# A change to a kernel

A Trainium2 kernel in raw Bass. Each change is traced through the code before it is run; then its result is given, and at the end why.

## The inputs

From the reference program:

~~~python
D_MODEL = 1024
BATCH = 1
SEQ = 512
DEPTH = 2
DEC_BATCH = 1
DEC_SEQ = 64
PAST_LEN = 128
CHUNK = 64
N_PAR_LAYERS = (DEPTH + 1) // 2
N_GM_LAYERS = DEPTH // 2
POOL_WINDOWS = (2, 4, 8, 16)
POOL_GROUPS = 4
POOL_GROUP_DIM = D_MODEL // 8
POOL_WIDTH = POOL_GROUPS * POOL_GROUP_DIM
POOL_STATE = max(POOL_WINDOWS) - 1
N_HEADS = 8
HEAD_DIM = D_MODEL // 16
N_KV_HEADS = 4
Q_PER_KV = N_HEADS // N_KV_HEADS
ATT_WIDTH = N_HEADS * HEAD_DIM
N_IDX_HEADS = 8
IDX_DIM = 64
TOPK_MAX = 256
Q_BLOCK = 128
ROPE_THETA = 500000.0
MIX_WIDTH = POOL_WIDTH + ATT_WIDTH
GM_CHUNK = 128
GM_HALF = D_MODEL
GM_GROUPS = 8
GM_GROUP_DIM = GM_HALF // GM_GROUPS
N_EXPERT_GROUPS = 4
EXPERTS_PER_GROUP = 8
N_EXPERTS = N_EXPERT_GROUPS * EXPERTS_PER_GROUP
TOPK_IN_GROUP = 2
D_EXPERT = D_MODEL // 4
MOE_BLOCK = 128
RMS_EPS = 1e-6
LN_EPS = 1e-5
kernel_name = "hybrid_pool_dsa_gmlp_hmoe_stream_step"
~~~

The reference program's inputs, by name, type and shape:

~~~text
x_prompt: float32 [1, 512, 1024]
x_sample: float32 [1, 64, 1024]
cache_k: float32 [1, 1, 128, 4, 64]
cache_v: float32 [1, 1, 128, 4, 64]
cache_idx_k: float32 [1, 1, 128, 64]
state_pool: float32 [1, 1, 15, 512]
norm_mix: float32 [2, 1024]
norm_ffn: float32 [2, 1024]
norm_final: float32 [1024]
par_w_in: float32 [1, 1024, 2120]
par_pool_w: float32 [1, 4, 128, 128]
par_pool_scale: float32 [1, 512]
par_w_out: float32 [1, 1024, 1024]
gm_w_in: float32 [1, 1024, 2048]
gm_ln_g: float32 [1, 1024]
gm_ln_b: float32 [1, 1024]
gm_ws: float32 [1, 8, 128, 128]
gm_bs: float32 [1, 8, 128]
gm_w_out: float32 [1, 1024, 1024]
moe_router_group: float32 [2, 1024, 4]
moe_router_expert: float32 [2, 1024, 32]
moe_w_gate: float32 [2, 32, 1024, 256]
moe_w_up: float32 [2, 32, 1024, 256]
moe_w_down: float32 [2, 32, 256, 1024]
~~~

## The kernel

This version passes the check below. Parts that the changes do not touch are left out, as marked.

~~~python
from contextlib import ExitStack
import numpy as np
import concourse.bass as bass
from concourse import mybir
F32 = mybir.dt.float32
F32R = mybir.dt.float32r
BF16 = mybir.dt.bfloat16
I32 = mybir.dt.int32
U32 = mybir.dt.uint32
ALU = mybir.AluOpType
ACT = mybir.ActivationFunctionType
AX = mybir.AxisListType
P = 128
D = 1024
C = D // P
# ... lines 16 to 18 left out
ROWS = [P] * (TP // P) + [TS]
T0 = [P * j for j in range(len(ROWS))]
NT = len(ROWS)
# ... lines 22 to 29 left out
NE, EG, NGRP = 32, 8, 4
FE = 256
BLK = 64
PAIRS = NE * BLK // P
MAIN = NE * BLK
NOV = 18
NPB = PAIRS + 1 + NOV // 2 + 1
STEPS = PAIRS + 1
# ... lines 38 to 40 left out
OVB = (NE + 2) * BLK
BIG = 1.0 * 2 ** 14
OOB = 1 << 15
# ... lines 44 to 52 left out
ROUND = 1.5 * 2.0 ** 29
CON = {}
_at = 0
for _name, _w in [("ident", P), ("cos", NT * 8), ("sin", NT * 8), ("tri", P), ("upper", P), ("ones", P),
                  ("iota", P), ("egrp", NE), ("base", NE), ("pick", NE), ("over", NE), ("iotak", NE), ("kept", NE), ("rcnt", NG * 16),
                  ("parts", 4 * NT)]:
# ... lines 59 to 61 left out
def constants():
# ... lines 63 to 78 left out
    put("iota", r)
    put("egrp", e // EG)
    put("base", e * BLK)
    put("pick", np.where(e < 6, -2.0, 0.01 * (e // 2)))
    put("over", (NE + e % 2 - 1) * BLK - e * BLK + BIG)
# ... lines 84 to 86 left out
    parts = np.zeros((P, 2, NT, 2), np.float32)
    for j in range(NT):
        for k in range(2):
            parts[:, 0, j, k], parts[:, 1, j, k] = 2 * T0[j] - OOB, 2 * r + k
    put("parts", parts.reshape(P, -1))
    return con
def build(nc, a, out):
    es = ExitStack()
    with es:
        sb = lambda name, shape, dt=F32: es.enter_context(nc.sbuf_tensor(name, shape, dt))
        sem = lambda name: es.enter_context(nc.semaphore(name))
        ps = [es.enter_context(nc.psum_tensor(f"bank{i}", [P, 512], F32)) for i in range(8)]
# ... lines 99 to 113 left out
        cbf = sb("cbf", [P, 2, P], BF16)
# ... lines 115 to 118 left out
        tab = sb("tab", [P, NPB, 2], I32)
        m8 = sb("m8", [P, 8])
        gates = sb("gates", [P, NT, 2])
        gix = sb("gix", [P, 2], I32)
        six = sb("six", [P, 2], I32)
        order_ = sb("order", [P, NE], I32)
        ovf = sb("ovf", [P, NOV + 2], I32)
        def c_(name, n=None):
            lo, hi = CON[name]
            v = con[:, lo:hi]
            return v.rearrange("p (a b) -> p a b", a=n) if n else v
        ident, cos, sin = c_("ident"), c_("cos", NT), c_("sin", NT)
# ... lines 131 to 142 left out
        assert at[0] <= 8192
# ... lines 144 to 150 left out
        assert at[0] <= 24576
# ... lines 152 to 179 left out
        xT = mid[:, 2048:4096].rearrange("p (b c n) -> p b c n", b=2, c=C)
# ... lines 181 to 185 left out
        hTf = ring[:, 0:C * T].rearrange("p (c t) -> p c t", c=C)
        rounded = lambda name, shape, at: nc.alloc_sbuf_tensor_at(name, shape, F32R, offset=at)
        hTl = rounded("hT_low", [P, C, T], ring_at)
        hTh = rounded("hT_high", [P, C, T], hT_at)
        dwl = rounded("dw_low", [P, 2, C, 512], dw_at)
        high = [rounded(f"dw_high{i}", [P, C, 512], ring_at + 4 * lo) for i, lo in enumerate((4608, 8704))] * 3
        gTh = rounded("gated_high", [P, C, T], ring_at + 4 * 12800)
        gTl = rounded("gated_low", [P, C, T], ring_at + 4 * 17408)
        rq = mid[:, 2048:6144]
        rat = [0]
        def rcut(n, k=None):
# ... lines 197 to 214 stand in the diff
        most = rcut(2).unsqueeze(2)
        ret = rcut(2 * PAIRS).rearrange("p (h i) -> p h i", h=2)
        exc = rcut(NE)
        dlt = rcut(NE)
        slt = rcut(NT * NE, NT)
        slo = [rcut(NT * NE, NT) for _ in range(2)]
        slf = rcut(NT * 2, NT)
# ... lines 222 to 230 stand in the diff
        slhi = rcut(2 * 2 * NT).bitcast(I32).rearrange("p (h a) -> p h a", h=2)
        lim = lem[:, 0, 0:NE]
        mine, moved = lem[:, 1, 0:PAIRS], lem[:, 1, PAIRS:2 * PAIRS]
        now, had, gap = lem[:, 2, 0:1], lem[:, 2, 1:2], lem[:, 2, 2:3]
        shift, step_ = lem[:, 2, 4:6], lem[:, 3, 0:NE]
        colv = lem[:, 4, 0:PAIRS]
        by_half = lambda w: w.rearrange("p (i h) -> p h i", h=2)
        assert rat[0] <= 4096
        s_con, s_small, s_xl = sem("con_loaded"), sem("small_loaded"), [sem(f"x_loaded{j}") for j in range(NT)]
        s_cache, s_gain, s_wr = sem("cache_loaded"), sem("gain_loaded"), sem("router_loaded")
        s_dw, s_dwf = [sem(f"dense_loaded{b}") for b in range(2)], sem("dense_used")
# ... lines 242 to 260 left out
        s_lz, s_lg, s_m, s_cnt, s_slot = sem("logits_zeroed"), sem("logits"), sem("choices"), sem("counts"), sem("slots")
        s_dc, s_bf = sem("vector_chain"), sem("bf16_consts")
        s_ovf, s_nrm4 = sem("overflow_table"), sem("gate_exp_in")
        s_ge, s_gat = sem("gate_exp"), sem("gates")
        s_tab, s_tabc = sem("slots_inverted"), sem("slot_tab_written")
# ... lines 266 to 270 left out
        s_lg3, s_lgc, s_root4, s_xt1 = (sem("logits_of_three_tiles"), sem("three_tiles_logits_copied"), sem("last_root"),
# ... lines 272 to 281 left out
        s_xt, s_xte, s_gud = sem("x_turned"), sem("xT_copied"), sem("gate_up_done")
# ... lines 283 to 288 left out
        o_wgu, o_wd, o_xg, o_t, o_te, o_gu = ([sem(f"ov_{n}{l}") for l in L2] for n in
                                              ("gate_up_loaded", "down_loaded", "gathered", "turned", "xT", "gate_up"))
# ... lines 291 to 302 left out
        UNIT = {t: n for n, t in enumerate(t for t in tasks if t[0] not in ("turn", "index"))}
# ... lines 304 to 308 left out
        logit_bank = (ps[6], ps[4])
# ... lines 310 to 317 left out
        def _(sp):
# ... lines 319 to 344 left out
            def weights(w, l, e, dst, signal):
                sp.dma_start(dst, a[w][l, bass.ds(e, 1)].rearrange("e (p c) n -> p (e c) n", c=C)).then_inc(signal, 16)
# ... lines 347 to 350 left out
            def downs(l, es_, dst, signal):
                for k in range(2):
                    sp.dma_start(dst[:, k], a["moe_w_down"][l, bass.ds(es_[k], 1)]
                                 .rearrange("e (p c) n -> p (e c) n", c=2)).then_inc(signal, 16)
            def store_rows(n, l, tiles=range(NT)):
                for j in tiles:
                    sp.wait_ge(s_h, NT * n + j + 1)
                    sp.dma_start(h_rows[l][T0[j]:T0[j] + ROWS[j], :], row(n, j)[0:ROWS[j], :]).then_inc(s_hst[j % 2], 16)
            def experts(l):
# ... lines 360 to 382 left out
                npairs = sp.value_load(ovf[0:1, NOV + 1:NOV + 2], min_val=0, max_val=NOV // 2)
                with sp.If(npairs > 0):
                    with sp.Fori(0, npairs) as m:
                        sp.wait_ge(o_d[l], m + 1)
                        es_ = [sp.value_load(ovf[0:1, bass.ds(2 * m + k, 1)], min_val=0, max_val=NE - 1) for k in range(2)]
                        for k, e in enumerate(es_):
                            weights("moe_w_gate", l, e, wgu[0][:, k, 0], o_wga[l])
                        for k, e in enumerate(es_):
                            weights("moe_w_up", l, e, wgu[0][:, k, 1], o_wgu[l])
                        for k, e in enumerate(es_):
# ... lines 393 to 431 left out
            downs(0, (4, 5), wdn[2], s_wd[2])
            sp.wait_ge(s_rope, 2 * NT)
            for o, lo, w in ((2, OK_, 256), (3, OV, 256), (4, OKI, 64)):
                dst = out[o][0, 0] if o == 4 else out[o][0, 0].rearrange("t h d -> t (h d)")
                sp.dma_start(dst.rearrange("(j p) n -> p j n", p=P), R[:, 0:4, lo:lo + w]).then_inc(s_kvo, 16)
                dst = out[o + 4][0, 0] if o == 4 else out[o + 4][0, 0].rearrange("t h d -> t (h d)")
                sp.dma_start(dst, R[0:TS, 4, lo:lo + w]).then_inc(s_kvo, 16)
            store_rows(1, 0, range(0, 3))
            sp.wait_ge(s_pv, NU)
            downs(0, (2, 3), wdn[1], s_wd[1])
            store_rows(1, 0, range(3, 4))
# ... lines 443 to 450 stand in the diff
                sp.wait_ge(s_xg[b], 16)
            third_pair(0, 0)
            load_gain(2)
            experts(0)
            combine(0)
            dense(8)
            for b in range(2):
                sp.dma_start(*((lng, a["gm_ln_g"][0].partition_broadcast(P)) if b else
                               (lnb, a["gm_ln_b"][0].partition_broadcast(P)))).then_inc(s_gml, 16)
            sp.dma_start(wsr, a["gm_ws"][0].rearrange("g t s -> t g s")).then_inc(s_gml, 16)
            load_router(1)
# ... lines 462 to 464 left out
            sp.dma_start(gbT, a["gm_bs"][0].partition_broadcast(P)).then_inc(s_gbt, 16)
            dense(10)
            sp.wait_ge(s_ln, NT)
            sp.dma_start(out[10][0, 0], v[0:TS, 4, :]).then_inc(s_gvo, 16)
            dense(11)
            dense(12)
            gate_ups(1, (0, 1), 0, (0,))
            downs(1, (4, 5), wdn[2], s_wd[2])
            third_pair(1, 1)
            gate_ups(1, (0, 1), 0, (1,))
            store_rows(3, 1, range(0, 3))
# ... lines 476 to 483 stand in the diff
            third_pair(1, 0)
            downs(1, (2, 3), wdn[1], s_wd[1])
            load_gain(4)
            experts(1)
            combine(1)
            for j in range(NT):
                sp.wait_ge(s_h, 4 * NT + j + 1)
                dst = out[0][0, T0[j]:T0[j] + P, :] if j < 4 else out[1][0]
                sp.dma_start(dst, row(4, j)[0:ROWS[j], :]).then_inc(s_hst[j % 2], 16)
            sp.wait_ge(s_hst[0], 16 * 9)
            sp.wait_ge(s_hst[1], 16 * 6)
# ... lines 495 to 497 left out
        def _(pool):
            done = [0]
            def link(ins):
                done[0] += 1
                ins.then_inc(s_pc, 1)
                pool.wait_ge(s_pc, done[0])
# ... lines 504 to 513 left out
            for g in range(NG):
# ... lines 515 to 521 left out
                pool.tensor_tensor(dst[:, XP0:XP0 + 16], src[:, XP0:XP0 + 16], c_("rcnt", NG)[:, g, :], ALU.mult)
# ... lines 523 to 526 left out
            def carry(signal, to, before):
                pool.wait_ge(signal, before)
                pool.tensor_tensor(cell[:, to:to + 1], cell[:, 4:5], cell[:, 5:6], ALU.add).then_inc(signal, 1)
            def gather(l, n, b, signal):
                pool.indirect_dma_start(xg[:, b, :], None, h_rows[l], bass.IndirectOffsetOnAxis(ap=tab[:, n, 0:1], axis=0),
                                        bounds_check=T - 1, oob_is_err=False).then_inc(signal, 16)
            def scatter(l, i, b):
                pool.wait_ge(s_yea, i + 1 + STEPS * l)
                pool.wait_ge(s_yed, i + 1 + STEPS * l)
                pool.indirect_dma_start(y_rows[l], bass.IndirectOffsetOnAxis(ap=tab[:, COLUMN[i], 1:2], axis=0), yb[:, b, :], None,
                                        bounds_check=2 * T - 1, oob_is_err=False).then_inc(s_sc[b], 16)
            def weights_low(q):
                for k in range(2):
                    pool.wait_ge(s_hi, 2 * (q - 7) + k + 1)
                    part = dw[:, q % 2, 4 * k:4 * k + 4, :]
                    pool.tensor_tensor(dwl[:, q % 2, 4 * k:4 * k + 4, :], part, high[q - 7][:, 4 * k:4 * k + 4, :].bitcast(F32),
                                       ALU.subtract).then_inc(s_lo, 1)
            def hT_low(j, written, before):
                pool.wait_ge(written, before + j + 1)
# ... lines 546 to 552 stand in the diff
                pool.wait_ge(s_rt4, 2 * (l + 1))
                for b in range(2):
                    gather(l, b, b, s_xg[b])
                pool.wait_ge(s_tabk, l + 1)
                for i in range(STEPS):
                    b = i % 2
                    if i + 2 <= STEPS:
                        pool.wait_ge(s_xt, i + 1 + STEPS * l)
                        if i + 2 < STEPS:
                            gather(l, COLUMN[i + 2], b, s_xg[b])
                        else:
                            gather(l, STEPS, b, o_xg[l])
                    scatter(l, i, b)
                pool.wait_ge(s_ovf, l + 1)
                npairs = pool.value_load(ovf[0:1, NOV + 1:NOV + 2], min_val=0, max_val=NOV // 2)
                with pool.If(npairs > 0):
# ... lines 569 to 571 left out
                    with pool.Fori(0, npairs) as m:
                        pool.wait_ge(o_t[l], m + 1)
                        carry(o_cry[l], 2 * l + 1, 7 * m + 1)
                        pool.tensor_copy(gix[:, :], tab[:, bass.ds(m + STEPS + 1, 1), :].rearrange("p a v -> p (a v)")).then_inc(o_cry[l], 1)
# ... lines 576 to 580 left out
                        pool.tensor_copy(six[:, :], tab[:, bass.ds(m + STEPS, 1), :].rearrange("p a v -> p (a v)")).then_inc(o_cry[l], 1)
# ... lines 582 to 601 left out
        def _(act):
            def copy(dst, src, scale=1.0):
                return act.activation(dst, src, ACT.Copy, scale=scale)
            def split(q):
# ... lines 606 to 610 left out
                for k in range(2):
                    copy(high[q - 7][:, 4 * k:4 * k + 4, :], dw[:, q % 2, 4 * k:4 * k + 4, :]).then_inc(s_hi, 1)
            def turned(j, dsts, low=None, at=None):
                low = 2 * (j % 2) if low is None else low
                at = T0[j] if at is None else at
                for dst in dsts:
                    for k in range(2):
                        ins = copy(dst[:, 4 * k:4 * k + 4, at:at + ROWS[j]],
                                   ps[low + k][:, :].rearrange("p (c t) -> p c t", c=4)[:, :, 0:ROWS[j]])
                return ins
# ... lines 621 to 629 left out
            def hT_copy(n, j, low=None):
                act.wait_ge(s_tp, TURNS[n] + j + 1)
                if n in (1, 3):
                    turned(j, (hTn,), low, 0).then_inc(s_ht, 1)
                elif n == 2:
                    turned(j, (hTh,), low).then_inc(s_hth, 1)
                    turned(j, (hTf,), low).then_inc(s_ht, 1)
                else:
                    turned(j, (hT,), low).then_inc(s_ht, 1)
            def last_copy(l, hf):
                act.wait_ge(s_rt4, 2 * l + hf + 1)
                copy(hT4[:, 4 * hf:4 * hf + 4, :], ps[hf][:, :].rearrange("p (c t) -> p c t", c=4)[:, :, 0:TS]).then_inc(s_rc4, 1)
            def last_rows(l):
                act.wait_ge(s_root4, l + 1)
                copy(row(2 * l + 1, 4)[0:TS, :], row(2 * l + 1, 4)[0:TS, :], st[0:TS, 18:19]).then_inc(s_h, 1)
# ... lines 645 to 666 left out
            def proj_copy(q, j):
# ... lines 668 to 670 left out
                if ROWS[j] == P:
                    copy(R[:, j, order(q):order(q) + QC], acc[:, 0:QC]).then_inc(s_pev, 1)
                else:
                    h = QC // 2
                    copy(R[0:TS, j, order(q):order(q) + h], acc[0:TS, 0:h])
                    copy(R[0:TS, j, order(q) + h:order(q) + QC], acc[TS:P, 0:h]).then_inc(s_pev, 1)
            def heads_turned(j):
# ... lines 678 to 680 left out
                copy(qT[:, :, T0[j]:T0[j] + ROWS[j]], b0[:, :, 0:ROWS[j]], -SCALE)
                dst = kT[:, :, T0[j]:T0[j] + P] if j < 4 else kTs[:, :, PAST:PAST + TS]
                copy(dst, b1[:, :, 0:ROWS[j]]).then_inc(s_te, 1)
            for task in tasks:
                if task[0] == "proj":
                    proj_copy(task[1], task[2])
                elif task[0] == "pool":
# ... lines 688 to 691 left out
                    if m % 2 == 0:
                        copy(line[:, g, XP0:XP0 + HALF], acc[:, 0:HALF]).then_inc(s_pev, 1)
                    else:
                        copy(line[:, g, XP0 + HALF:XP0 + TP], acc[:, 0:TP - HALF])
                        copy(line[:, g, XS0:LINE], acc[:, TP - HALF:HALF]).then_inc(s_pev, 1)
                elif task[0] == "state":
# ... lines 698 to 700 left out
                    copy(pool_out[task[1]][0:HIST, :], unit_bank(n)[0:HIST, :]).then_inc(s_pev, 1)
                elif task[0] == "map":
# ... lines 703 to 706 left out
                    if g < NG:
                        copy(R[:, 0:4, OQI + P * g:OQI + P * (g + 1)], acc[:, :].rearrange("p (j t) -> p j t", j=4),
                             pscale[:, g:g + 1]).then_inc(s_pev, 1)
                    else:
                        for k in range(NG):
                            ins = copy(heads_in[4][k][:, 0:TS], acc[:, TS * k:TS * (k + 1)], pscale[:, k:k + 1])
                        ins.then_inc(s_pev, 1)
                elif task[0] == "turn":
# ... lines 715 to 721 left out
                    if i == 0:
                        copy(kiTs[:, 0:PAST], b0[:, 0, :])
                        copy(line[:, :, XS0 - HIST:XS0], ps[0][:, 128:192].rearrange("p (g n) -> p g n", g=4)[:, :, 0:HIST])
                        copy(kTs[:, :, 0:PAST], b1).then_inc(s_te, 1)
                    else:
                        j = i - 1
                        copy(qiT[:, :, T0[j]:T0[j] + ROWS[j]], b0[:, :, 0:ROWS[j]])
                        dst = kiT[:, T0[j]:T0[j] + P] if j < 4 else kiTs[:, PAST:PAST + TS]
                        copy(dst, b1[:, 0, 0:ROWS[j]]).then_inc(s_te, 1)
# ... lines 731 to 744 left out
            def probsT(u):
# ... lines 746 to 752 left out
                if b < 4:
                    copy(dst[:, 0:b + 1, :], src[:, 0:b + 1, :]).then_inc(s_pte, 1)
                else:
                    copy(dst[:, 0, 0:TS], src[:, 0, 0:TS])
                    copy(dst[0:TS, 1, 0:TS], src[0:TS, 1, 0:TS]).then_inc(s_pte, 1)
            def heads(g):
                b, k = g // NKV, g % NKV
                act.wait_ge(s_pv, 2 * g + 2)
                copy(heads_in[b][4 + k][:, 0:ROWS[b]], ps[4][:, 0:ROWS[b]]).then_inc(s_oe, 1)
# ... lines 762 to 776 left out
                    if g % 4 == 0:
                        square(1, j, 2 * j + 2)
                    elif g % 4 == 2:
                        hT_copy(1, j, 0)
            act.activation(eps[:, 2:3], eps[:, 0:1], ACT.Sqrt)
            square(1, 3, 8)
            hT_copy(1, 3, 2)
            last_copy(0, 0)
            square(1, 4, 10)
            last_copy(0, 1)
            last_rows(0)
            def experts(l):
# ... lines 789 to 801 stand in the diff
                        act.wait_ge(s_hh, i + STEPS * l)
                    act.activation(sg, ps[2 + b][:, 0:FE], ACT.Silu).then_inc(s_sg, 1)
                    if not last:
                        turned(i + 1, 1 - b, first and b == 0)
                    act.wait_ge(s_dd, i + 1 + STEPS * l)
# ... lines 807 to 814 stand in the diff
                    rest(2 * r, 0, r)
                    rest(2 * r + 1, 1, r)
                rest(STEPS - 1, 0, STEPS // 2, last=True)
                act.wait_ge(s_ovf, l + 1)
                npairs = act.value_load(ovf[0:1, NOV + 1:NOV + 2], min_val=0, max_val=NOV // 2)
                with act.If(npairs > 0):
                    with act.Fori(0, npairs) as m:
                        act.wait_ge(o_t[l], m + 1)
                        for k in range(2):
                            ins = copy(xT[:, 1, 4 * k:4 * k + 4, :], ps[k][:, :].rearrange("p (c t) -> p c t", c=4))
                        ins.then_inc(o_te[l], 1)
                        act.wait_ge(o_gu[l], m + 1)
# ... lines 827 to 829 left out
                        copy(yb[:, 1, 512:1024], ps[7][:, :]).then_inc(o_y[l], 1)
# ... lines 831 to 853 left out
            def gated_high(n):
                act.wait_ge(s_gu, n + 1)
                copy(gTh[:, n, :], ut[:, n % 2, :]).then_inc(s_gth, 1)
# ... lines 857 to 871 left out
        def _(dve):
            done = [0]
            def link(ins):
                done[0] += 1
                ins.then_inc(s_dc, 1)
                dve.wait_ge(s_dc, done[0])
# ... lines 878 to 895 left out
            def last_by_gain(n, hf):
                cols = slice(hf * 512, hf * 512 + 512)
# ... lines 898 to 902 left out
            def norm(n, first):
                first(0)
                dve.wait_ge(s_gain, 16 * (n + 1))
                for j in range(NT):
                    if j + 1 < NT:
                        first(j + 1)
                    norm_tile(n, j)
            def rope(j, lo, nh, dup, dst_n):
# ... lines 911 to 913 left out
                co = cos[0:r, j, :].unsqueeze(1).to_broadcast([r, nh, 8])
                si = sin[0:r, j, :].unsqueeze(1).to_broadcast([r, nh, 8])
# ... lines 916 to 926 left out
            dve.tensor_copy(cbf[:, 0, :], c_("upper"))
            dve.tensor_copy(cbf[:, 1, :], c_("ones")).then_inc(s_bf, 1)
            norm(0, lambda j: None)
            dve.wait_ge(s_cache, 64)
            dve.tensor_copy(kdc[:, 0, :].rearrange("p (b n) -> p b n", b=2), kic.unsqueeze(1).to_broadcast([P, 2, HD]))
            for g in range(NKV):
                ins = dve.tensor_copy(kdc[:, 1 + g, :].rearrange("p (b n) -> p b n", b=2),
                                      ckr[:, g * HD:(g + 1) * HD].unsqueeze(1).to_broadcast([P, 2, HD]))
            ins.then_inc(s_dup, 1)
            def index_rope(j):
                dve.wait_ge(s_pev, UNIT["proj", 1, j] + 1)
                rope(j, OQI, NIH + 1, (kdi[0:ROWS[j], j % 2, :].rearrange("p (b n) -> p b n", b=2),
                                       R[0:ROWS[j], j, OKI:OKI + HD].unsqueeze(1).to_broadcast([ROWS[j], 2, HD])), j + 1)
            def heads_rope(j):
# ... lines 941 to 944 left out
                rope(j, OQ, NH + NKV, (kd[0:r, j % 2].rearrange("p a (b n) -> p a b n", b=2),
                                       R[0:r, j, OK_:OK_ + 256].rearrange("p (a n) -> p a n", a=NKV).unsqueeze(2)
                                       .to_broadcast([r, NKV, 2, HD])), j + 6)
# ... lines 948 to 1011 left out
            def choose(lo, hi):
                n, t = hi - lo, slice(lo, hi)
                bc = lambda name: c_(name)[:, 0:NE].unsqueeze(1).to_broadcast([P, n, NE])
                lg4 = ls[:, t, 0:NGRP]
                link(dve.tensor_reduce(mg[:, t, :], lg4, AX.X, ALU.max))
                link(dve.tensor_tensor(lg4, lg4, mg[:, t, :].to_broadcast([P, n, NGRP]), ALU.subtract))
                link(dve.tensor_scalar(igp[:, t, :], lg4, 0.0, float(NGRP), ALU.is_lt, ALU.mult))
                link(dve.tensor_tensor(igp[:, t, :], igp[:, t, :], c_("iota")[:, 0:NGRP].unsqueeze(1).to_broadcast([P, n, NGRP]), ALU.add))
                link(dve.tensor_reduce(igf[:, t, :], igp[:, t, :], AX.X, ALU.min))
                link(dve.tensor_tensor(lem[:, t, :], bc("egrp"), igf[:, t, :].to_broadcast([P, n, NE]), ALU.not_equal))
                link(dve.scalar_tensor_tensor(lem[:, t, :], lem[:, t, :], NEG, ls[:, t, 4:36], ALU.mult, ALU.add))
                for j in range(lo, hi):
                    ins = dve.max(me[:, j, :], lem[:, j, :])
                link(ins)
                for j in range(lo, hi):
                    ins = dve.max_index(ie[:, j, :].bitcast(U32), me[:, j, :], lem[:, j, :])
# ... lines 1028 to 1030 left out
                for k in range(2):
                    ins = dve.tensor_tensor(oh[k][:, t, :], bc("iota"), ief[:, t, k:k + 1].to_broadcast([P, n, NE]), ALU.is_equal)
                link(ins)
            def choose_early(l):
                dve.wait_ge(s_lg3, l + 1)
                dve.memset(nov[:, 0:1], 0.0)
                dve.memset(val[:, :, PAIRS:PAIRS + 1], 1.0)
                dve.tensor_copy(ls[:, 0:3, :], logit_bank[l][:, 0:108].rearrange("p (j n) -> p j n", j=3)).then_inc(s_lgc, 1)
                dve.wait_ge(s_lgc, l + 1)
                choose(0, 3)
                dve.tensor_tensor(mbf[:, 0:3, :], oh[0][:, 0:3, :], oh[1][:, 0:3, :], ALU.add)
# ... lines 1042 to 1079 left out
                    if n == 2 * NT - 1:
                        last_by_gain(3, 1)
                    if hf:
                        norm_tile(2 * k + 1, j)
                    if n == 2 * NT - 2:
                        last_by_gain(3, 0)
                        choose_early(1)
            def route(l):
                bc = lambda name: c_(name)[:, 0:NE].unsqueeze(1).to_broadcast([P, NT, NE])
                dve.wait_ge(s_lg, l + 1)
                dve.tensor_copy(ls[:, 3, :], logit_bank[l][:, 108:144])
                link(dve.tensor_scalar(ls[:, 4, :], logit_bank[l][:, 144:180], st[:, 18:19], None, ALU.mult))
# ... lines 1092 to 1102 stand in the diff
                dve.scalar_tensor_tensor(by_half(lim), ret, -BIG, by_half(c_("over")), ALU.mult, ALU.add)
# ... lines 1104 to 1110 stand in the diff
                for k in range(2):
                    ins = dve.tensor_tensor(slo[k], slt, oh[k], ALU.mult)
                link(ins)
                for k in range(2):
                    ins = dve.tensor_reduce(slf[:, :, k:k + 1], slo[k], AX.X, ALU.add)
                link(ins)
                slot_i = slf.rearrange("p j k -> p (j k)")
                link(dve.tensor_copy(slhi[:, 0], slot_i))
                dve.tensor_scalar(slhi[:, 1], slhi[:, 0], P - 1, None, ALU.bitwise_and)
                link(dve.tensor_scalar(slhi[:, 0], slhi[:, 0], 7, None, ALU.logical_shift_right))
                link(dve.tensor_copy(slh, slhi))
                dve.tensor_tensor(ohl, c_("iota").unsqueeze(1).to_broadcast([P, 2 * NT, P]),
                                  slh[:, 1].unsqueeze(2).to_broadcast([P, 2 * NT, P]), ALU.is_equal)
                link(dve.tensor_tensor(ohh, c_("iota")[:, 0:NPB].unsqueeze(1).to_broadcast([P, 2 * NT, NPB]),
                                       slh[:, 0].unsqueeze(2).to_broadcast([P, 2 * NT, NPB]), ALU.is_equal))
                parts = c_("parts", 2)
# ... lines 1127 to 1135 stand in the diff
                link(dve.tensor_tensor(by_half(step_), by_half(step_), shift.unsqueeze(2).to_broadcast([P, 2, PAIRS]), ALU.mult))
                dve.tensor_tensor(order_[:, :], step_, c_("iota")[:, 0:NE], ALU.add).then_inc(s_ord, 1)
                colp = ps[5][:, 192:192 + PAIRS]
                for h in range(2):
                    ins = dve.tensor_copy(mine[64 * h:64 * h + 64, :], ret[64 * h:64 * h + 64, h, :])
                link(ins)
                link(dve.tensor_tensor(moved, mine, colp, ALU.mult))
                dve.tensor_reduce(had, mine, AX.X, ALU.add)
                link(dve.tensor_reduce(now, moved, AX.X, ALU.add))
# ... lines 1145 to 1151 stand in the diff
                link(dve.tensor_scalar(inc, inc, -float(OVB - BLK), 1.0 / BLK, ALU.add, ALU.mult))
                link(dve.tensor_tensor(ov1, c_("iota")[:, 0:NOV].unsqueeze(2).to_broadcast([P, NOV, NE]), inc.unsqueeze(1).to_broadcast([P, NOV, NE]), ALU.is_ge))
                link(dve.tensor_reduce(ov2[:, 0:NOV].unsqueeze(2), ov1, AX.X, ALU.add))
                link(dve.tensor_scalar(ov2[:, 0:NOV], ov2[:, 0:NOV], float(NE - 1), None, ALU.min))
                link(dve.tensor_copy(ov2[:, NOV:NOV + 1], inc[:, NE - 1:NE]))
                link(dve.tensor_scalar(ov2[:, NOV + 1:NOV + 2], inc[:, NE - 1:NE], 1.0, None, ALU.add))
                link(dve.tensor_copy(ovf[:, :], ov2))
                dve.tensor_scalar(ovf[:, NOV + 1:NOV + 2], ovf[:, NOV + 1:NOV + 2], 1, None, ALU.logical_shift_right).then_inc(s_ovf, 1)
                dve.wait_ge(s_ge, l + 1)
                link(dve.tensor_reduce(gdf[:, :, 0:1], gex, AX.X, ALU.add))
                link(dve.tensor_scalar(gdf[:, :, 1:2], gsm[:, :, 1:2], 1.0, None, ALU.add))
# ... lines 1163 to 1171 stand in the diff
                    if not (first and b == 0):
                        dve.wait_ge(s_ht2, i + STEPS * l)
                    dve.tensor_tensor(hh, sg, ps[2 + b][:, FE:2 * FE], ALU.mult).then_inc(s_hh, 1)
                    dve.wait_ge(s_ht2, i + 1 + STEPS * l)
                    if not first:
                        dve.wait_ge(s_dd, i - 1 + STEPS * l)
                    dve.tensor_copy(hhT[:, b], ps[4][:, 0:256].rearrange("p (c n) -> p c n", c=2)).then_inc(s_hte, 1)
                    dve.wait_ge(s_dd, i + 1 + STEPS * l)
                    if not first:
                        dve.wait_ge(s_sc[b], 16 * g + 16 * FILLED[b] * l)
                    dve.tensor_copy(yb[:, b, 0:512], ps[6][:, :]).then_inc(s_yed, 1)
# ... lines 1183 to 1189 left out
                npairs = dve.value_load(ovf[0:1, NOV + 1:NOV + 2], min_val=0, max_val=NOV // 2)
# ... lines 1191 to 1222 left out
            for k in range(2):
                ins = dve.tensor_tensor(wsm[:, 4 * k:4 * k + 4, :], ps[k][:, :].rearrange("p (g n) -> p g n", g=4),
                                        c_("tri").unsqueeze(1).to_broadcast([P, 4, P]), ALU.mult)
# ... lines 1226 to 1247 left out
            def gate(n):
# ... lines 1249 to 1253 left out
                dve.tensor_tensor(um[:, 0:TP].rearrange("p (j t) -> p j t", j=4), ps[lo][:, :].rearrange("p (j t) -> p j t", j=4),
                                  gbT[:, n, :].unsqueeze(1).to_broadcast([P, 4, P]), ALU.add)
# ... lines 1256 to 1268 left out
        def _(pe):
# ... lines 1270 to 1285 left out
            def split_product(acc, q, j, hi, lo, ready=None, between=None):
                cols = slice(T0[j], T0[j] + ROWS[j])
                for c in range(C):
# ... lines 1289 to 1292 left out
                    for n, (left, right) in enumerate(((hi, high[q - 7]), (hi, dwl[:, q % 2]), (lo, high[q - 7]))):
# ... lines 1294 to 1296 left out
            def late_low_product(acc, q, j, hi, lo, between):
                cols = slice(T0[j], T0[j] + ROWS[j])
                pe.wait_ge(s_hth, j + 1)
                for c in range(C):
                    if c == C // 2:
                        between()
                    for n, right in enumerate((high[q - 7], dwl[:, q % 2])):
# ... lines 1304 to 1308 left out
            def plain_steps(bank, q, j, w, left, signal, n):
                r = ROWS[j]
                for c in range(C):
# ... lines 1312 to 1315 left out
                    if c == C - 1:
                        ins.then_inc(signal, 1)
                        if j == NT - 1:
                            pe.wait_ge(signal, n + 1)
# ... lines 1320 to 1414 left out
            def logits(l, i):
# ... lines 1416 to 1420 left out
                for c in range(C):
                    ins = pe.matmul(logit_bank[l][0:r, 36 * i:36 * i + 36], hTn[:, c, 0:r], wr[:, c, :],
# ... lines 1423 to 1432 left out
            def last_logits(l, hf):
                pe.wait_ge(s_rc4, 2 * l + hf + 1)
                for c in range(4 * hf, 4 * hf + 4):
                    ins = pe.matmul(logit_bank[l][0:TS, 144:180], hT4[:, c, :], wr[:, c, :], start=(c == 0), stop=(c == C - 1))
# ... lines 1437 to 1460 left out
            def probs_turn(g):
# ... lines 1462 to 1468 left out
                for u in (2 * g, 2 * g + 1):
                    pe.wait_ge(s_pr, u + 1)
                    for c, (k, _) in enumerate(chunks(b)):
                        ins = turn(ps[u % 2][0:k, c * P:c * P + r], sm[0:r, u % 4, c * P:c * P + k], r)
                    ins.then_inc(s_ptp, 1)
            def values(g):
# ... lines 1475 to 1482 left out
                for c, (k, vals) in enumerate(ch):
# ... lines 1484 to 1553 left out
                        pe.wait_ge(s_ops, 10 * k + n + 1)
                        pe.nop().then_inc(s_dwf, 1)
                    if NT + 1 < n < 2 * NT - 1:
                        logits(k, j - 2)
                    if NT < n < 2 * NT - 1:
                        norm_turn(2 * k + 1, j - 1)
                last_tiles(k)
            def route(l):
                pe.wait_ge(s_m, l + 1)
                pe.wait_ge(s_bf, 1)
                for j in range(NT):
# ... lines 1565 to 1576 stand in the diff
                        ins = pe.matmul(ps[5][:, 192:192 + NPB], ohl[0:r, i, :], sval[0:r, h, i],
                                        start=(i == 0 and h == 0), stop=(i == 2 * NT - 1 and h == 1))
                ins.then_inc(s_tab, 1)
            def experts(l):
                def turn_rows(b):
                    for c in range(C):
                        ins = turn(ps[c // 4][:, (c % 4) * P:(c % 4 + 1) * P], xg[:, b, c:D:C], P)
                    return ins
                def up(b, w, first=False, up_landed=None, over=False):
                    for i in range(2):
                        if up_landed and i:
                            pe.wait_ge(*up_landed)
                        for c in range(C):
                            if first and i == 0 and c == C // 2:
                                pe.wait_ge(s_xt1, l + 1)
                            for k in range(2):
                                ins = pe.matmul(ps[2 + b][64 * k:64 * k + 64, FE * i:FE * i + FE],
                                                xT[:, b, c, 64 * k:64 * k + 64], w[:, k, i, c, :], start=(c == 0), stop=(c == C - 1))
# ... lines 1595 to 1608 left out
                def turned(i, b, g, first=False):
                    pe.wait_ge(s_xg[b], 16 * g + 16 * FILLED[b] * l)
                    if not first:
                        pe.wait_ge(s_xte, i + STEPS * l)
                    turn_rows(b).then_inc(s_xt, 1)
                def pair(i, b, g, w, gw, first=False, last=False):
                    landed = 32 * gw + 32 * FILLS[w] * l
                    pe.wait_ge(s_wga[w], landed)
                    pe.wait_ge(s_xte, i + 1 + STEPS * l)
                    if not first:
                        pe.wait_ge(s_hh, i - 1 + STEPS * l)
                    up(b, wgu[w], first and b == 0, (s_wgu[w], landed)).then_inc(s_gud, 1)
                    if not last:
                        turned(i + 1, 1 - b, g + b)
                    pe.wait_ge(s_hh, i + 1 + STEPS * l)
                    if not (first and b == 0):
                        pe.wait_ge(s_hte, i + STEPS * l)
                    turn_hidden().then_inc(s_ht2, 1)
                    pe.wait_ge(s_wd[w], 32 * gw + 32 * FILLS[w] * l)
                    pe.wait_ge(s_hte, i + 1 + STEPS * l)
                    if not (first and b == 0):
                        pe.wait_ge(s_yea, i + STEPS * l)
# ... lines 1631 to 1636 stand in the diff
                pair(3, 1, 2, 0, 2)
                pair(4, 0, 3, 1, 2)
                pair(5, 1, 3, 2, 2)
                with pe.Fori(3, AFTER // 2) as r:
                    pair(2 * r, 0, r + 1, 0, r)
                    pair(2 * r + 1, 1, r + 1, 1, r)
                pair(AFTER, 0, AFTER // 2 + 1, 1, AFTER // 2 - 1)
                for i in range(AFTER + 1, STEPS):
                    if i == STEPS - 1:
                        pe.wait_ge(s_dd, STEPS - 1 + STEPS * l)
                        pe.nop().then_inc(o_d[l], 1)
                    pair(i, i % 2, i // 2 + 1, (i - 1) % 2, (i - 1) // 2, last=i == STEPS - 1)
                pe.wait_ge(s_ovf, l + 1)
                npairs = pe.value_load(ovf[0:1, NOV + 1:NOV + 2], min_val=0, max_val=NOV // 2)
# ... lines 1651 to 1689 left out
            def u_in(n):
                q, cols = 9 + n // 4, slice(n % 4 * P, (n % 4 + 1) * P)
# ... lines 1692 to 1694 left out
                for c in range(C):
                    for i, (w, rows) in enumerate(((high[q - 7], hTh), (dwl[:, q % 2], hTh), (high[q - 7], hTl))):
                        for k in range(2):
                            ins = pe.matmul(ps[u_bank(n) + k][:, 0:HALF], w[:, c, cols], rows[:, c, k * HALF:(k + 1) * HALF],
# ... lines 1699 to 1730 left out
def kernel(**inputs):
# ... lines 1732 to 1740 left out
    outs = [nc.dram_tensor(f"out_{i}", shape, F32, kind="ExternalOutput").ap() for i, shape in enumerate(_OUTS)]
# ... lines 1742 to 1744 left out
~~~

## The check

Each version is built for the chip and then run in the instruction-level simulator with its race detector on. The run must end, and the outputs must be finite and agree with the reference within bounds. A version can fail by a data race, a semaphore race, a deadlock, NaN or inf, wrong values, a read of memory that it has not written, or a refusal by the build. The simulator fills memory that was never written with NaN and refuses most reads of bytes that still belong to an earlier tile.

## Change 1, to the kernel above

~~~diff
--- before.py
+++ after.py
@@ -197,18 +197,23 @@
             w = rq[:, rat[0]:rat[0] + n]
             rat[0] += n
             return w.rearrange("p (j n) -> p j n", j=k) if k else w
-        ls = rcut(NT * 36, NT)
+        qoh = rcut(NT * 4 * BLK // 2).bitcast(BF16).rearrange("p (j e r) -> p j e r", j=NT, e=4)
+        qval = rcut(16).bitcast(BF16)[:, 0:NT * 6].rearrange("p (j q v) -> p j q v", j=NT, q=2)
+        qm = rcut(NT * 4, NT)
+        qrank = rcut(NT * 4, NT)
+        qhigh = rcut(2)
         igp = rcut(NT * NGRP, NT)
         mg = rcut(NT, NT)
         igf = rcut(NT, NT)
-        lem = rcut(NT * NE, NT)
         me = rcut(NT * 8, NT)
         ie = rcut(NT * 8, NT)
+        assert rat[0] <= C * P
+        rat[0] = C * P
+        ls = rcut(NT * 36, NT)
+        lem = rcut(NT * NE, NT)
         ief = rcut(NT * 2, NT)
         oh = [rcut(NT * NE, NT) for _ in range(2)]
         mbf = rcut(NT * NE // 2).bitcast(BF16).rearrange("p (j n) -> p j n", j=NT)
-        cnt = rcut(NE)
-        cnti = rcut(NE).bitcast(I32)
         nov = rcut(NE + 1)
         inc = rcut(NE)
         val = rcut(2 * (PAIRS + 1)).rearrange("p (h i) -> p h i", h=2)
@@ -222,9 +227,10 @@
         gex = rcut(NT * 4, NT)
         gsm = rcut(NT * 2, NT)
         gdf = rcut(NT * 2, NT)
-        ov1 = rcut(NOV * NE, NOV)
         ov2 = rcut(NOV + 2)
-        ohl = rcut(NT * P).bitcast(BF16).rearrange("p (a n) -> p a n", a=2 * NT)
+        first_or_ov = rcut(NT * P)
+        ohl = first_or_ov.bitcast(BF16).rearrange("p (a n) -> p a n", a=2 * NT)
+        ov1 = first_or_ov[:, 0:NOV * NE].rearrange("p (j n) -> p j n", j=NOV)
         ohh = rcut(2 * NT * NPB, 2 * NT)
         sval = rcut(2 * NT * NPB).bitcast(BF16).rearrange("p (h a q) -> p h a q", h=2, a=2 * NT)
         slh = rcut(2 * 2 * NT).rearrange("p (h a) -> p h a", h=2)
@@ -443,8 +449,8 @@
             sp.wait_ge(s_ops, 2 * NT)
             sp.wait_ge(s_kvo, 16 * 6)
             downs(0, (0, 1), wdn[0], s_wd[0])
+            store_rows(1, 0, range(4, NT))
             gate_ups(0, (2, 3), 1, (0,))
-            store_rows(1, 0, range(4, NT))
             gate_ups(0, (2, 3), 1, (1,))
             third_pair(0, 1)
             for b in range(2):
@@ -476,8 +482,8 @@
             sp.wait_ge(s_dwf, 13)
             downs(1, (0, 1), wdn[0], s_wd[0])
             store_rows(3, 1, range(3, 4))
+            store_rows(3, 1, range(4, NT))
             gate_ups(1, (2, 3), 1, (0,))
-            store_rows(3, 1, range(4, NT))
             gate_ups(1, (2, 3), 1, (1,))
             for b in range(2):
                 sp.wait_ge(s_xg[b], 16 * FILLED[b] + 16)
@@ -546,7 +552,7 @@
                 cols = slice(T0[j], T0[j] + ROWS[j])
                 pool.tensor_tensor(hTl[:, :, cols], hTf[:, :, cols], hTh[:, :, cols].bitcast(F32), ALU.subtract).then_inc(s_hl, 1)
             for l in range(2):
-                pool.wait_ge(s_tabc, l + 1)
+                pool.wait_ge(s_tabc, 2 * l + 1)
                 for b in range(2):
                     pool.wait_ge(s_hst[b], 16 * ((3 - b) * (l + 1)))
                 pool.wait_ge(s_tp, (2 * NT - 1) * (l + 1))
@@ -789,13 +795,19 @@
                 act.wait_ge(s_nrm4, l + 1)
                 act.activation(gex[:, :, :], ls[:, :, 0:4], ACT.Exp)
                 act.activation(gsm[:, :, 1:2], gdf[:, :, 0:1], ACT.Exp).then_inc(s_ge, 1)
-                def turned(i, b, first=False, halves=2):
+                def turned(i, b, first=False):
                     act.wait_ge(s_xt, i + 1 + STEPS * l)
-                    if not first:
+                    if first:
+                        act.wait_ge(s_gat, l + 1)
+                    else:
                         act.wait_ge(s_gud, i - 1 + STEPS * l)
-                    for k in range(halves):
+                    for k in range(2):
                         ins = copy(xT[:, b, 4 * k:4 * k + 4, :], ps[k][:, :].rearrange("p (c t) -> p c t", c=4))
                     ins.then_inc(s_xte, 1)
+                def first_turned():
+                    act.wait_ge(s_xt, 1 + STEPS * l)
+                    for k, signal in enumerate((s_xte, s_xt1)):
+                        copy(xT[:, 0, 4 * k:4 * k + 4, :], ps[k][:, :].rearrange("p (c t) -> p c t", c=4)).then_inc(signal, 1)
                 def rest(i, b, g, first=False, last=False):
                     act.wait_ge(s_gud, i + 1 + STEPS * l)
                     if not (first and b == 0):
@@ -807,8 +819,7 @@
                     if not first:
                         act.wait_ge(s_sc[b], 16 * g + 16 * FILLED[b] * l)
                     copy(yb[:, b, 512:1024], ps[7][:, :]).then_inc(s_yea, 1)
-                act.wait_ge(s_gat, l + 1)
-                turned(0, 0, True, 1)
+                first_turned()
                 rest(0, 0, 0, True)
                 rest(1, 1, 0, True)
                 with act.Fori(1, STEPS // 2) as r:
@@ -1092,11 +1103,29 @@
                 choose(3, NT)
                 dve.nop().then_inc(s_nrm4, 1)
                 dve.tensor_tensor(mbf[:, 3:NT, :], oh[0][:, 3:NT, :], oh[1][:, 3:NT, :], ALU.add).then_inc(s_m, 1)
-                dve.wait_ge(s_cnt, l + 1)
-                link(dve.tensor_scalar(nov[:, 1:NE + 1], ps[5][:, 160:192], -0.5 * (BLK + 1), ROUND, ALU.add, ALU.add))
+                parts = c_("parts", 2).rearrange("p h (j k) -> p h j k", j=NT)
+                dve.tensor_tensor(qm, oh[0][:, :, 0:4], oh[1][:, :, 0:4], ALU.add)
+                dve.tensor_copy(qval[:, :, :, 0], parts[:, 0])
+                link(dve.tensor_tensor(qval[:, :, :, 1:3], oh[1][:, :, 0:4].rearrange("p j (q i) -> p j q i", q=2),
+                                       parts[:, 1, :, 0:1].unsqueeze(2).to_broadcast([P, NT, 2, 2]), ALU.add))
+                dve.wait_ge(s_cnt, 2 * l + 1)
+                pp = ps[5][:, 0:160].rearrange("p (j n) -> p j n", j=NT)
+                link(dve.scalar_tensor_tensor(qrank, pp[:, :, 0:4], 1.0, qm, ALU.add, ALU.mult))
+                dve.tensor_tensor(qoh, c_("iota")[:, 1:BLK + 1].unsqueeze(1).unsqueeze(1).to_broadcast([P, NT, 4, BLK]),
+                                  qrank.unsqueeze(3).to_broadcast([P, NT, 4, BLK]), ALU.is_equal).then_inc(s_slot, 1)
+                dve.wait_ge(s_cnt, 2 * l + 2)
+                link(dve.tensor_scalar(nov[:, 1:NE + 1], logit_bank[1 - l][:, 0:NE], -0.5 * (BLK + 1), ROUND, ALU.add, ALU.add))
                 link(dve.tensor_scalar(nov[:, 1:NE + 1], nov[:, 1:NE + 1], -ROUND, 0.0, ALU.add, ALU.max))
                 novh = by_half(nov[:, 1:NE + 1])
                 link(dve.scalar_tensor_tensor(val[:, :, 0:PAIRS], novh, float(BLK), by_half(c_("pick")), ALU.is_equal, ALU.add))
+                dve.wait_ge(s_tab, 2 * l + 1)
+                found = ps[7][:, 0:6].rearrange("p (q v) -> p q v", q=2)
+                link(dve.tensor_scalar(qhigh, found[:, :, 0], float(OOB), None, ALU.add))
+                for h in range(2):
+                    rows = slice(64 * h, 64 * h + 64)
+                    ins = dve.tensor_tensor(tab[rows, 0:2, 1], qhigh[rows, :], found[rows, :, 1 + h], ALU.add)
+                link(ins)
+                dve.tensor_scalar(tab[:, 0:2, 0], tab[:, 0:2, 1], 1, None, ALU.logical_shift_right).then_inc(s_tabc, 1)
                 link(dve.tensor_reduce(most, val, AX.X, ALU.max))
                 link(dve.tensor_tensor(ret, val[:, :, 0:PAIRS], most.to_broadcast([P, 2, PAIRS]), ALU.is_ge))
                 link(dve.scalar_tensor_tensor(novh, ret, -float(BLK), novh, ALU.mult, ALU.add))
@@ -1104,7 +1133,6 @@
                 link(dve.tensor_tensor_scan(exc, c_("ones")[:, 0:NE], nov[:, 0:NE], float(OVB - BLK), ALU.mult, ALU.add))
                 link(dve.tensor_tensor(dlt, exc, c_("base"), ALU.subtract))
                 link(dve.tensor_tensor(dlt, dlt, lim, ALU.min))
-                pp = ps[5][:, 0:160].rearrange("p (j n) -> p j n", j=NT)
                 link(dve.scalar_tensor_tensor(slt, pp, float(BLK), dlt.unsqueeze(1).to_broadcast([P, NT, NE]), ALU.is_ge, ALU.mult))
                 link(dve.tensor_tensor(slt, slt, pp, ALU.add))
                 link(dve.tensor_tensor(slt, slt, bc("base"), ALU.add))
@@ -1127,9 +1155,9 @@
                 for h in range(2):
                     ins = dve.tensor_tensor(sval[:, h], ohh, parts[:, h].unsqueeze(2).to_broadcast([P, 2 * NT, NPB]), ALU.mult)
                 ins.then_inc(s_slot, 1)
-                dve.wait_ge(s_tab, l + 1)
-                link(dve.tensor_scalar(tab[:, :, 1], ps[5][:, 192:192 + NPB], float(OOB), None, ALU.add))
-                dve.tensor_scalar(tab[:, :, 0], tab[:, :, 1], 1, None, ALU.logical_shift_right).then_inc(s_tabc, 1)
+                dve.wait_ge(s_tab, 2 * l + 2)
+                link(dve.tensor_scalar(tab[:, 2:NPB, 1], ps[5][:, 194:192 + NPB], float(OOB), None, ALU.add))
+                dve.tensor_scalar(tab[:, 2:NPB, 0], tab[:, 2:NPB, 1], 1, None, ALU.logical_shift_right).then_inc(s_tabc, 1)
                 link(dve.tensor_tensor(by_half(step_), ret, by_half(c_("iotak")), ALU.mult))
                 link(dve.tensor_reduce(shift.unsqueeze(2), by_half(step_), AX.X, ALU.add))
                 link(dve.tensor_tensor(by_half(step_), by_half(c_("kept")), ret, ALU.subtract))
@@ -1145,7 +1173,7 @@
                 dve.scalar_tensor_tensor(gap, colp[:, KEPT // 2:KEPT // 2 + 1], had, now, ALU.mult, ALU.subtract)
                 link(dve.scalar_tensor_tensor(moved, c_("iota")[:, 0:PAIRS], float(KEPT // 2), mine, ALU.is_equal, ALU.subtract))
                 link(dve.scalar_tensor_tensor(colv, moved, gap, colp, ALU.mult, ALU.subtract))
-                dve.wait_ge(s_tabc, l + 1)
+                dve.wait_ge(s_tabc, 2 * l + 2)
                 link(dve.tensor_scalar(tab[:, 3:PAIRS, 1], colv[:, 3:PAIRS], -1.0, float(OOB), ALU.mult, ALU.add))
                 dve.tensor_scalar(tab[:, 3:PAIRS, 0], tab[:, 3:PAIRS, 1], 1, None, ALU.logical_shift_right).then_inc(s_tabk, 1)
                 link(dve.tensor_tensor(inc, exc, nov[:, 1:NE + 1], ALU.add))
@@ -1163,9 +1191,6 @@
                 link(dve.tensor_tensor(gdf[:, :, 0:1], gdf[:, :, 0:1], gdf[:, :, 1:2], ALU.mult))
                 link(dve.reciprocal(gates[:, :, 0:1], gdf[:, :, 0:1]))
                 dve.tensor_tensor(gates[:, :, 1:2], gates[:, :, 0:1], gsm[:, :, 1:2], ALU.mult).then_inc(s_gat, 1)
-                dve.wait_ge(s_gat, l + 1)
-                dve.wait_ge(s_xt, 1 + STEPS * l)
-                dve.tensor_copy(xT[:, 0, 4:8, :], ps[1][:, :].rearrange("p (c t) -> p c t", c=4)).then_inc(s_xt1, 1)
             def experts(l):
                 def pair(i, b, g, first=False):
                     dve.wait_ge(s_sg, i + 1 + STEPS * l)
@@ -1565,12 +1590,21 @@
                     for i in range(j + 1):
                         k, r = ROWS[i], ROWS[j]
                         w = cbf[0:k, 0, 0:r] if i == j else cbf[0:k, 1, 0:r]
-                        pe.matmul(ps[5][0:r, NE * j:NE * j + NE], w, mbf[0:k, i, :], start=(i == 0), stop=(i == j))
+                        ins = pe.matmul(ps[5][0:r, NE * j:NE * j + NE], w, mbf[0:k, i, :], start=(i == 0), stop=(i == j))
+                ins.then_inc(s_cnt, 1)
                 for i in range(NT):
-                    ins = pe.matmul(ps[5][:, 160:192], cbf[0:ROWS[i], 1, :], mbf[0:ROWS[i], i, :],
+                    ins = pe.matmul(logit_bank[1 - l][:, 0:NE], cbf[0:ROWS[i], 1, :], mbf[0:ROWS[i], i, :],
                                     start=(i == 0), stop=(i == NT - 1))
                 ins.then_inc(s_cnt, 1)
-                pe.wait_ge(s_slot, l + 1)
+                pe.wait_ge(s_slot, 2 * l + 1)
+                for q in range(2):
+                    for j in range(NT):
+                        r = ROWS[j]
+                        ins = pe.matmul(ps[7][:, 3 * q:3 * q + 3], qoh[0:r, j, 2 * q:2 * q + 2, :].rearrange("p e r -> p (e r)"),
+                                        qval[0:r, j, q, :], start=(j == 0), stop=(j == NT - 1))
+                ins.then_inc(s_tab, 1)
+            def whole_table(l):
+                pe.wait_ge(s_slot, 2 * l + 2)
                 for i in range(2 * NT):
                     for h in range(2):
                         r = ROWS[i // 2]
@@ -1631,6 +1665,7 @@
                         pe.wait_ge(s_yed, i + STEPS * l)
                     down(b, wdn[w]).then_inc(s_dd, 1)
                 turned(0, 0, 1, True)
+                whole_table(l)
                 pair(0, 0, 1, 0, 1, first=True)
                 pair(1, 1, 1, 1, 1, first=True)
                 pair(2, 0, 2, 2, 1)
~~~

### Trace

1. The diff in order.
 - `rq` is recut: `qoh`, `qval`, `qm`, `qrank`, `qhigh`, `igp`, `mg`, `igf`, `me`, `ie` go below word 1024; `ls`, `lem` and the rest start at 1024; `cnt` and `cnti` go; `ov1` shares words with `ohl`.
 - SP: the tile 4 row store moves ahead of one `gate_ups`, in both layers.
 - Pool: the first `s_tabc` wait becomes `2 * l + 1`.
 - ACT: `first_turned` replaces the half turn and signals `s_xte`, then `s_xt1`; the `s_gat` wait moves into `turned(..., first=True)`.
 - DVE: a short table for experts 0 to 3 writes `tab` columns 0 and 1 from `ps[7]`; totals come from `logit_bank[1 - l]`; the full table writes `tab[:, 2:NPB]`; the `xT` copy goes.
 - PE: two `s_cnt` signals, a small product into `ps[7]`, and `whole_table` placed after `turned(0, 0, 1, True)`.

2. Space. NT is 5, NPB 27, STEPS 17. The low part is 640+16+20+20+2+20+5+5+40+40 = 808 words, under 1024. From 1024: `ls` 1204, `lem` 1364, `ief` 1374, `oh` 1694, `mbf` 1774, `nov` 1807, `inc` 1839, `val` 1873, `most` 1875, `ret` 1907, `exc` 1939, `dlt` 1971, `slt` 2131, `slo` 2451, `slf` 2461, the three gate cuts 2501, `ov2` 2521, the shared cut 3161, `ohh` 3431, `sval` 3701, `slh` 3721, `slhi` 3741. The assert at 4096 holds.

3. Does `ov1` overwrite `ohl` while PE reads it? `ov1` takes 18*32 = 576 of 640 words. DVE writes it after `dve.wait_ge(s_tab, 2 * l + 2)`, which the last `whole_table` matmul raises, so PE has finished with `ohl`.

4. The new ACT write: `xT[:, 0]` is `mid[:, 2048:3072]`, words 0 to 1023 of `rq`, and it is now written before `s_gat`. The chain is `s_xt` from PE, `s_xg[0]` from the gather, `s_tabc` 2l+1 from DVE. At that signal `qhigh` has been read, `qoh` and `qval` were consumed before `s_tab` 2l+1, and `igp` to `ie` belong to `choose`, whose visible results feed linked steps. Printed DVE lines after it touch only names at 1024 or above. `xT[:, 1]` is words 1024 to 2047: `turned(1, 1, True)` waits for `s_gat`, the last DVE instruction of the route. Ordered.

5. What about early writes at the new addresses? In the printed lines `choose_early` used to stay below 1024; it now reaches `val` at 1873, that is `mid` 3072 to 3921. The uses of that part of `mid` at that moment are in lines left out. The printed lines show no clash.

6. Values of the short table. `qrank` is (pp+1)*qm, so an unrouted token gives 0 and ranks 0 to 63 give 1 to 64, matching `c_("iota")[:, 1:BLK + 1]`; rank 64 gives 65 and matches nothing. `qval` column 0 is 2*T0-32768, multiples of 256 from -32768 to -31744, exact in bf16; columns 1 and 2 are at most 254+1 = 255, also exact. Output row 64h+r of group q belongs to expert 2q+h and takes `found[rows, :, 1 + h]`, built from `oh[1]` of that same expert. The sum with 32768 gives 2t+k; an empty slot gives 32768, out of bounds as before. In the full table, ranks below 64 land at `base` plus rank, so columns 0 and 1 agree with it.

7. Operand legality. `qoh` is [P,5,4,64] with broadcasts on both inputs, three free dimensions. `qoh` for one j and q is 128 contiguous columns, rhs three columns, output 128 partitions. `qrank` reads one PSUM input (`pp`) and one SBUF input; the `tab` write reads `qhigh` from SBUF and `found` from PSUM. The Trainium skill allows one PSUM tensor input for VectorE. Rows 64 to 127 of tile 4 in `pp` are read by the retained `slt` line as well, and the matmuls use `0:r`.

8. DVE chain. `qm` and the first `qval` write carry no link, but the third instruction does, and it comes later on the same queue before `qrank`. `qrank`, `qhigh` and the two `tab` writes are each linked before their readers. `qoh` signals `s_slot`, after the `qval` completion was waited for.

9. PSUM banks. PE finishes `pp` in `ps[5]` and signals `s_cnt` 2l+1; DVE then reads `ps[5]` while PE writes totals to `ps[4]` (l=0) or `ps[6]` (l=1). DVE reads totals after 2l+2 while PE writes `ps[7]`. DVE reads `ps[7]` after `s_tab` 2l+1 while PE turns into `ps[0]` and `ps[1]`. `whole_table` returns to `ps[5]` only after `s_slot` 2l+2, when every `pp` read is past. `turn_hidden` and `down`, which reuse 4, 6 and 7, follow `s_hh` and `s_hte`, later DVE work. The skill's rule on banks (PSUM collisions raise an error) is met at each pair. The logits in the other bank are copied by DVE before this point. The three-column groups in `ps[7]` run one after the other, so a start that clears the bank's bits harms no open group.

10. Could the engines block one another? For l=0: DVE signals `s_slot` 1, PE `s_tab` 1, DVE `s_tabc` 1, Pool gathers columns 0 and 1, PE turns. DVE meanwhile reaches `s_slot` 2 without needing ACT or the gather, PE runs `whole_table` and signals `s_tab` 2, and DVE sets `s_tabc` 2 and `s_tabk` 1. DVE then waits for `s_ge`, which ACT raised before `first_turned`. ACT's later wait for `s_gat` therefore ends. For l=1 the numbers are 3 and 4, on each side.

11. The first pair. `up` waits `s_xt1` at c = 4, so PE's `turned(1, ...)`, which follows, overwrites `ps[1]` only after ACT copied it; `ps[0]` is covered by `s_xte` 1. One `s_xte` per turn remains: 17 a layer. One `s_xt1` remains per layer.

12. `tab` columns: the gather reads columns 0 and 1 while DVE writes columns 2 to 26, different bytes. `COLUMN` reads wait for `s_tabk`, after `s_tabc` 2l+2.

13. SP: the tile 4 store waits `s_h` 10 (20 in layer 1). In layer 0 it comes from `last_rows`, which waits on `s_root4`, not on the `gate_ups` now behind it; store order on each `s_hst` is unchanged. `third_pair(0, 0)` may start sooner, since `s_xg` comes sooner; a pair of weight blocks is 8192 words, too big for `mid` beside `xT` and `rq`, and the rows it follows are stored before the gather.

14. No fault follows from the printed lines. The riskiest access is ACT's early write of `xT[:, 0]` over route scratch, closed by `assert rat[0] <= C * P` with the `s_tabc` 2l+1 chain. What stays open is `choose_early` reaching further into `mid`. The forecast is a pass.

Verdict before the run: it passes the check (chance of passing: 76 in 100).

### Result

The version passed the check.

## Why change 1 passed

A near version failed with a data race:

~~~text
PsumBankConflict: PSUM bank conflict (core 0): DVE READ(bank5) and the earlier PE WRITE(bank5) both use PSUM bank 5, partitions 0-31, and nothing orders them: the earlier instruction is PE instruction #845 and engine DVE is only synchronized with PE instructions through #841.
Prior Instruction I-5774 :  PE Matmult out=[dt.float32@bank5_set+160:[[512, 128], [1, 32]]] in=[dt.bfloat16@mid_set+7580:[[14336, 128], [1, 32]], dt.bfloat16@cbf_set+128:[[256, 128], [1, 128]]] start_tensor_calc=False stop_tensor_calc=False tile_size=(128, 128) tile_position=(0, 0) 
[cut]
~~~

From that version to this one:

~~~diff
--- before.py
+++ after.py
@@ -1115,5 +1115,5 @@
                                   qrank.unsqueeze(3).to_broadcast([P, NT, 4, BLK]), ALU.is_equal).then_inc(s_slot, 1)
                 dve.wait_ge(s_cnt, 2 * l + 2)
-                link(dve.tensor_scalar(nov[:, 1:NE + 1], ps[5][:, 160:192], -0.5 * (BLK + 1), ROUND, ALU.add, ALU.add))
+                link(dve.tensor_scalar(nov[:, 1:NE + 1], logit_bank[1 - l][:, 0:NE], -0.5 * (BLK + 1), ROUND, ALU.add, ALU.add))
                 link(dve.tensor_scalar(nov[:, 1:NE + 1], nov[:, 1:NE + 1], -ROUND, 0.0, ALU.add, ALU.max))
                 novh = by_half(nov[:, 1:NE + 1])
@@ -1594,5 +1594,5 @@
                 ins.then_inc(s_cnt, 1)
                 for i in range(NT):
-                    ins = pe.matmul(ps[5][:, 160:192], cbf[0:ROWS[i], 1, :], mbf[0:ROWS[i], i, :],
+                    ins = pe.matmul(logit_bank[1 - l][:, 0:NE], cbf[0:ROWS[i], 1, :], mbf[0:ROWS[i], i, :],
                                     start=(i == 0), stop=(i == NT - 1))
                 ins.then_inc(s_cnt, 1)
~~~

The change splits one count signal in two. PE now raises `s_cnt` after the prefix matmuls into `ps[5][:, 0:160]`, then starts the totals matmuls and raises `s_cnt` again. After `dve.wait_ge(s_cnt, 2 * l + 1)` DVE reads `pp`, which is in `ps[5]`, to form `qrank`, and nothing orders that read against the totals matmuls. What keeps it right is the totals' destination, `logit_bank[1 - l][:, 0:NE]`: `ps[4]` for l=0, `ps[6]` for l=1.

In the near version the totals went to `ps[5][:, 160:192]`. Its message names a PE Matmult with output `bank5_set+160:[[512, 128], [1, 32]]`, one of those totals, against a DVE read of bank 5 synchronized with PE only through #841, while the write is #845. The DVE instruction is not named; the `qrank` read is likely, as the totals read waits for `2 * l + 2`. The columns 0 to 159 and 160 to 191 are disjoint, yet the bank and partitions coincide.

The deciding rule, from the message and the PSUM page, is that two engines must be ordered per bank and quadrant, not per address. The kernel before the change also kept the totals in bank 5, but there the only `s_cnt` increment came after all of them.

On a chip. No chip run of this version is shown, and a pass in the simulator leaves that open.

The trace in hindsight. The forecast was right. Step 9 decided it: "DVE then reads `ps[5]` while PE writes totals to `ps[4]` (l=0) or `ps[6]` (l=1)" is exactly what separates this version from the near one. The recount holds: the scratch ends at word 3741, the shared cut is 640 words against 576, and `NPB` is 27. One clause of step 9 is inexact: PE's turn into `ps[0]` and `ps[1]` does not run while DVE reads `ps[7]`, since it waits for `s_xg[0]`, whose gather waits for `s_tabc` 2l+1, raised after that read; this only makes the order safer. Step 5 rested on left-out lines, the other uses of `mid` when `choose_early` runs; the pass settles that doubt for the simulator's check. Step 13's claim about what `third_pair` loads, and step 9's order for `turn_hidden` and `down`, also lean on lines partly left out; the run found no race there.

To carry over. When one completion signal is split so that a consumer starts earlier, check which PSUM bank the producer's remaining matmuls write. Disjoint columns of the bank being read do not separate the two engines.
